# Ordering of the GpSimd setup instructions in the front phase (silu_wide, pick, hand-over to the weight-split loop)

A Trainium2 kernel in raw Bass, reviewed for correctness before it was run.

## The reference

~~~python
import math
import jax, jax.numpy as jnp
from jax import lax
import numpy as np
D_MODEL = 1024
BATCH = 1
SEQ = 1024
DEPTH = 2
DEC_BATCH = 1
DEC_SEQ = 32
PAST_LEN = 2048
CHUNK = 64
EPS = 1e-6
DH = 64
H_A = D_MODEL // (2 * DH)
A_W = H_A * DH
H_I = 8
D_I = 64
K_TOP = 256
QBLK = 64
N_BUCKETS = 32
T5_MAX_DIST = 1024
DK_B = 128
DV_B = 128
H_B = D_MODEL // (2 * DV_B)
B_KW = H_B * DK_B
B_VW = H_B * DV_B
H_C = D_MODEL // DH
C_W = H_C * DH
C_BACK = 8
C_WIN = C_BACK * CHUNK
REL_CLIP = 128
D_FF = ((-(-8 * D_MODEL // 3) + 255) // 256) * 256
N_EVEN = (DEPTH + 1) // 2
N_ODD = DEPTH // 2
EVEN_SIZES = (A_W, A_W, A_W, H_I * D_I, D_I, H_I, B_KW, B_KW, B_VW, B_VW)
EVEN_IN = sum(EVEN_SIZES)
kernel_name = "hybrid_streaming_dsa_hgrn2_chunkband"
F32 = jnp.float32
def _split(z, sizes):
    out, off = [], 0
    for s in sizes:
        out.append(z[..., off:off + s])
        off += s
    return out
def _rmsnorm(x, g):
    xf = x.astype(F32)
    y = xf * lax.rsqrt(jnp.mean(xf * xf, axis=-1, keepdims=True) + EPS)
    return (y * g.astype(F32)).astype(x.dtype)
def _adaln(c, w_ada, b_ada):
    mod = jnp.einsum('bd,de->be', jax.nn.silu(c), w_ada) + b_ada
    return jnp.split(mod, 6, axis=-1)
def _modulate(x, g, shift, scale):
    return _rmsnorm(x, g) * (1 + scale[:, None]) + shift[:, None]
def _swiglu(h, wg, wu, wd):
    a = jnp.einsum('btd,df->btf', h, wg)
    b = jnp.einsum('btd,df->btf', h, wu)
    return jnp.einsum('btf,fd->btd', jax.nn.silu(a) * b, wd)
def _t5_bucket(rel):
    nb = N_BUCKETS // 2
    max_exact = nb // 2
    base = jnp.where(rel > 0, nb, 0)
    n = jnp.abs(rel)
    large = max_exact + (jnp.log(jnp.maximum(n, 1).astype(F32) / max_exact)
                         / math.log(T5_MAX_DIST / max_exact) * (nb - max_exact)).astype(jnp.int32)
    large = jnp.minimum(large, nb - 1)
    return base + jnp.where(n < max_exact, n, large)
def _dsa_attend(q, qi, wi, k, v, ki, q_pos, k_pos, t5_table, k_sel):
    B, T = q.shape[:2]
    blk = min(QBLK, T)
    nb = T // blk
    def blocks(a):
        return jnp.moveaxis(a.reshape(B, nb, blk, *a.shape[2:]), 1, 0)
    k_chunk = k_pos // CHUNK
    def one_block(xs):
        qb, qib, wb, pb = xs
        s = jnp.einsum('bthd,bsd->bths', qib, ki).astype(F32) * (D_I ** -0.5)
        score = jnp.einsum('bth,bths->bts', wb.astype(F32) * (H_I ** -0.5), jax.nn.relu(s))
        q_chunk = pb // CHUNK
        adm = k_chunk[None, :] <= q_chunk[:, None]
        score = jnp.where(adm[None], score, -jnp.inf)
        _, idx = lax.top_k(score, k_sel)
        ks = jax.vmap(lambda kk, ii: kk[ii])(k, idx)
        vs = jax.vmap(lambda vv, ii: vv[ii])(v, idx)
        sel_pos = k_pos[idx]
        valid = (sel_pos // CHUNK) <= q_chunk[None, :, None]
        bias = t5_table[_t5_bucket(sel_pos - pb[None, :, None])]
        logits = (jnp.einsum('bthd,btkhd->bhtk', qb, ks).astype(F32) * (DH ** -0.5)
                  + jnp.moveaxis(bias, -1, 1).astype(F32))
        logits = jnp.where(valid[:, None], logits, -jnp.inf)
        p = jax.nn.softmax(logits, axis=-1)
        return jnp.einsum('bhtk,btkhd->bthd', p.astype(vs.dtype), vs)
    out = lax.map(one_block, (blocks(q), blocks(qi), blocks(wi), q_pos.reshape(nb, blk)))
    return jnp.moveaxis(out, 0, 1).reshape(B, T, H_A, DH)
def _hgrn2_chunk(S0, xs):
    q, k, v, g = xs
    T = q.shape[1]
    G = jnp.cumsum(g, axis=1)
    causal = jnp.tril(jnp.ones((T, T), dtype=bool))[None, :, :, None, None]
    decay = jnp.exp(jnp.where(causal, G[:, :, None] - G[:, None, :], -jnp.inf))
    att = jnp.einsum('bthk,btshk,bshk->bhts', q, decay, k)
    o = (jnp.einsum('bhts,bshv->bthv', att, v)
         + jnp.einsum('bthk,bhkv->bthv', q * jnp.exp(G), S0))
    G_end = G[:, -1]
    S = (jnp.exp(G_end)[..., None] * S0
         + jnp.einsum('bshk,bshv->bhkv', k * jnp.exp(G_end[:, None] - G), v))
    return S, o
def _hgrn2_scan(S0, q, k, v, g):
    B, T = q.shape[:2]
    blk = min(CHUNK, T)
    n = T // blk
    def to_chunks(a):
        return jnp.moveaxis(a.reshape(B, n, blk, *a.shape[2:]), 1, 0)
    S, o = lax.scan(_hgrn2_chunk, S0, (to_chunks(q), to_chunks(k), to_chunks(v), to_chunks(g)))
    return S, jnp.moveaxis(o, 0, 1).reshape(B, T, H_B, DV_B)
def _even_mixer(h, k_past, v_past, ki_past, S0, q_pos, k_pos, k_sel,
                w_in, w_out, t5_table, lb, g_norm):
    B, T = h.shape[:2]
    z = jnp.einsum('btd,de->bte', h, w_in)
    qa, ka, va, qi, ki, wi, qb, fb, ib, gb = _split(z, EVEN_SIZES)
    qa = qa.reshape(B, T, H_A, DH)
    ka = ka.reshape(B, T, H_A, DH)
    va = va.reshape(B, T, H_A, DH)
    qi = qi.reshape(B, T, H_I, D_I)
    if k_past is None:
        k_all, v_all, ki_all = ka, va, ki
    else:
        k_all = jnp.concatenate([k_past.astype(ka.dtype), ka], axis=1)
        v_all = jnp.concatenate([v_past.astype(va.dtype), va], axis=1)
        ki_all = jnp.concatenate([ki_past.astype(ki.dtype), ki], axis=1)
    oa = _dsa_attend(qa, qi, wi, k_all, v_all, ki_all, q_pos, k_pos, t5_table, k_sel)
    qh = jax.nn.silu(qb.astype(F32)).reshape(B, T, H_B, DK_B)
    f = lb + (1.0 - lb) * jax.nn.sigmoid(fb.astype(F32))
    kh = (1.0 - f).reshape(B, T, H_B, DK_B)
    gh = jnp.log(f).reshape(B, T, H_B, DK_B)
    vh = ib.astype(F32).reshape(B, T, H_B, DV_B)
    S, ob = _hgrn2_scan(S0.astype(F32), qh, kh, vh, gh)
    ob = ob * lax.rsqrt(jnp.mean(ob * ob, axis=-1, keepdims=True) + EPS)
    ob = ob.reshape(B, T, B_VW) * g_norm.astype(F32) * jax.nn.silu(gb.astype(F32))
    mix = jnp.concatenate([oa.reshape(B, T, A_W), ob.astype(oa.dtype)], axis=-1)
    return jnp.einsum('bte,ed->btd', mix, w_out), ka, va, ki, S
def _band_attend(q, k, v, q_pos, k_pos, rel_table):
    rel = jnp.clip(q_pos[:, None] - k_pos[None, :], -REL_CLIP, REL_CLIP) + REL_CLIP
    bias = jnp.moveaxis(rel_table[rel], -1, 0).astype(F32)
    logits = jnp.einsum('bthd,bshd->bhts', q, k).astype(F32) * (DH ** -0.5) + bias[None]
    logits = jnp.where((k_pos >= 0)[None, None, None, :], logits, -jnp.inf)
    p = jax.nn.softmax(logits, axis=-1)
    return jnp.einsum('bhts,bshd->bthd', p.astype(v.dtype), v)
def _chunk_band_prompt(q, k, v, rel_table):
    B, T = q.shape[:2]
    n = T // CHUNK
    pad = ((0, 0), (C_WIN, 0), (0, 0), (0, 0))
    kp = jnp.pad(k, pad)
    vp = jnp.pad(v, pad)
    qc = jnp.moveaxis(q.reshape(B, n, CHUNK, H_C, DH), 1, 0)
    def one_chunk(xs):
        qn, ci = xs
        start = ci * CHUNK
        kb = lax.dynamic_slice_in_dim(kp, start, C_WIN + CHUNK, axis=1)
        vb = lax.dynamic_slice_in_dim(vp, start, C_WIN + CHUNK, axis=1)
        q_pos = start + jnp.arange(CHUNK)
        k_pos = start - C_WIN + jnp.arange(C_WIN + CHUNK)
        return _band_attend(qn, kb, vb, q_pos, k_pos, rel_table)
    out = lax.map(one_chunk, (qc, jnp.arange(n)))
    return jnp.moveaxis(out, 0, 1).reshape(B, T, H_C, DH)
def _odd_project(h, w_in):
    B, T = h.shape[:2]
    z = jnp.einsum('btd,de->bte', h, w_in)
    q, k, v = _split(z, (C_W, C_W, C_W))
    return q.reshape(B, T, H_C, DH), k.reshape(B, T, H_C, DH), v.reshape(B, T, H_C, DH)
def setup_inputs(seed: int = 0) -> dict:
    key = jax.random.key(seed)
    ks = jax.random.split(key, 26)
    def nrm(k, shape, s):
        return jax.random.normal(k, shape, F32) * s
    c_buf = min(C_WIN, PAST_LEN)
    return {
        "x_prompt": nrm(ks[0], (BATCH, SEQ, D_MODEL), 1.0),
        "x_sample": nrm(ks[1], (DEC_BATCH, DEC_SEQ, D_MODEL), 1.0),
        "c_prompt": nrm(ks[2], (BATCH, D_MODEL), 1.0),
        "c_sample": nrm(ks[3], (DEC_BATCH, D_MODEL), 1.0),
        "cache_a_k": nrm(ks[4], (N_EVEN, DEC_BATCH, PAST_LEN, H_A, DH), 1.0),
        "cache_a_v": nrm(ks[5], (N_EVEN, DEC_BATCH, PAST_LEN, H_A, DH), 1.0),
        "cache_a_kidx": nrm(ks[6], (N_EVEN, DEC_BATCH, PAST_LEN, D_I), 1.0),
        "state_b": nrm(ks[7], (N_EVEN, DEC_BATCH, H_B, DK_B, DV_B), 0.5),
        "cache_c_k": nrm(ks[8], (N_ODD, DEC_BATCH, c_buf, H_C, DH), 1.0),
        "cache_c_v": nrm(ks[9], (N_ODD, DEC_BATCH, c_buf, H_C, DH), 1.0),
        "w_ada": nrm(ks[10], (DEPTH, D_MODEL, 6 * D_MODEL), 0.3 * D_MODEL ** -0.5),
        "b_ada": nrm(ks[11], (DEPTH, 6 * D_MODEL), 0.02),
        "norm_mix": 1.0 + nrm(ks[12], (DEPTH, D_MODEL), 0.05),
        "norm_ffn": 1.0 + nrm(ks[13], (DEPTH, D_MODEL), 0.05),
        "norm_final": 1.0 + nrm(ks[14], (D_MODEL,), 0.05),
        "w_in_even": nrm(ks[15], (N_EVEN, D_MODEL, EVEN_IN), D_MODEL ** -0.5),
        "w_out_even": nrm(ks[16], (N_EVEN, A_W + B_VW, D_MODEL), (A_W + B_VW) ** -0.5),
        "t5_table": nrm(ks[17], (N_BUCKETS, H_A), 0.5),
        "lb_logits": nrm(ks[18], (N_EVEN + 1, B_KW), 0.5),
        "norm_b_out": 1.0 + nrm(ks[19], (N_EVEN, B_VW), 0.05),
        "w_in_odd": nrm(ks[20], (N_ODD, D_MODEL, 3 * C_W), D_MODEL ** -0.5),
        "w_out_odd": nrm(ks[21], (N_ODD, C_W, D_MODEL), C_W ** -0.5),
        "rel_table_c": nrm(ks[22], (N_ODD, 2 * REL_CLIP + 1, H_C), 0.5),
        "w_ffn_gate": nrm(ks[23], (DEPTH, D_MODEL, D_FF), D_MODEL ** -0.5),
        "w_ffn_up": nrm(ks[24], (DEPTH, D_MODEL, D_FF), D_MODEL ** -0.5),
        "w_ffn_down": nrm(ks[25], (DEPTH, D_FF, D_MODEL), D_FF ** -0.5),
    }
def reference(x_prompt, x_sample, c_prompt, c_sample, cache_a_k, cache_a_v, cache_a_kidx, state_b,
              cache_c_k, cache_c_v, w_ada, b_ada, norm_mix, norm_ffn, norm_final, w_in_even, w_out_even,
              t5_table, lb_logits, norm_b_out, w_in_odd, w_out_odd, rel_table_c,
              w_ffn_gate, w_ffn_up, w_ffn_down):
    Bp, T = x_prompt.shape[:2]
    Bs, Ts = x_sample.shape[:2]
    P = cache_a_k.shape[2]
    c_buf = cache_c_k.shape[2]
    lb_all = jnp.cumsum(jax.nn.softmax(lb_logits.astype(F32), axis=0), axis=0)
    pos_p = jnp.arange(T)
    pos_s = P + jnp.arange(Ts)
    kpos_s = jnp.arange(P + Ts)
    cpos_s = jnp.concatenate([P - c_buf + jnp.arange(c_buf), pos_s])
    ksel_p = min(K_TOP, T // 4)
    ksel_s = min(K_TOP, (P + Ts) // 4)
    c_keep = min(C_WIN, T)
    xp, xs = x_prompt, x_sample
    akp, avp, aip, bsp, ckp, cvp = [], [], [], [], [], []
    aks, avs, ais, bss, cks, cvs = [], [], [], [], [], []
    for l in range(DEPTH):
        sh1p, sc1p, g1p, sh2p, sc2p, g2p = _adaln(c_prompt, w_ada[l], b_ada[l])
        sh1s, sc1s, g1s, sh2s, sc2s, g2s = _adaln(c_sample, w_ada[l], b_ada[l])
        hp = _modulate(xp, norm_mix[l], sh1p, sc1p)
        hs = _modulate(xs, norm_mix[l], sh1s, sc1s)
        if l % 2 == 0:
            e = l // 2
            lb = lb_all[e]
            mp, ka, va, ki, S = _even_mixer(hp, None, None, None, jnp.zeros((Bp, H_B, DK_B, DV_B), F32),
                                            pos_p, pos_p, ksel_p, w_in_even[e], w_out_even[e],
                                            t5_table, lb, norm_b_out[e])
            akp.append(ka); avp.append(va); aip.append(ki); bsp.append(S)
            ms, ka, va, ki, S = _even_mixer(hs, cache_a_k[e], cache_a_v[e], cache_a_kidx[e], state_b[e],
                                            pos_s, kpos_s, ksel_s, w_in_even[e], w_out_even[e],
                                            t5_table, lb, norm_b_out[e])
            aks.append(ka); avs.append(va); ais.append(ki); bss.append(S)
        else:
            o = l // 2
            q, k, v = _odd_project(hp, w_in_odd[o])
            op = _chunk_band_prompt(q, k, v, rel_table_c[o])
            mp = jnp.einsum('bte,ed->btd', op.reshape(Bp, T, C_W), w_out_odd[o])
            ckp.append(k[:, T - c_keep:]); cvp.append(v[:, T - c_keep:])
            q, k, v = _odd_project(hs, w_in_odd[o])
            k_all = jnp.concatenate([cache_c_k[o].astype(k.dtype), k], axis=1)
            v_all = jnp.concatenate([cache_c_v[o].astype(v.dtype), v], axis=1)
            osm = _band_attend(q, k_all, v_all, pos_s, cpos_s, rel_table_c[o])
            ms = jnp.einsum('bte,ed->btd', osm.reshape(Bs, Ts, C_W), w_out_odd[o])
            cks.append(k); cvs.append(v)
        xp = xp + g1p[:, None] * mp
        xs = xs + g1s[:, None] * ms
        hp = _modulate(xp, norm_ffn[l], sh2p, sc2p)
        hs = _modulate(xs, norm_ffn[l], sh2s, sc2s)
        xp = xp + g2p[:, None] * _swiglu(hp, w_ffn_gate[l], w_ffn_up[l], w_ffn_down[l])
        xs = xs + g2s[:, None] * _swiglu(hs, w_ffn_gate[l], w_ffn_up[l], w_ffn_down[l])
    y_prompt = _rmsnorm(xp, norm_final)
    y_sample = _rmsnorm(xs, norm_final)
    a_k_p = jnp.stack(akp); a_v_p = jnp.stack(avp); a_kidx_p = jnp.stack(aip); b_state_p = jnp.stack(bsp)
    c_k_p = jnp.stack(ckp); c_v_p = jnp.stack(cvp)
    a_k_s = jnp.stack(aks); a_v_s = jnp.stack(avs); a_kidx_s = jnp.stack(ais); b_state_s = jnp.stack(bss)
    c_k_s = jnp.stack(cks); c_v_s = jnp.stack(cvs)
    return (y_prompt, y_sample, a_k_p, a_v_p, a_kidx_p, b_state_p, c_k_p, c_v_p,
            a_k_s, a_v_s, a_kidx_s, b_state_s, c_k_s, c_v_s)
_drawn_inputs = setup_inputs
def setup_inputs(seed=0):
    import zlib
    import numpy as np
    out = dict(_drawn_inputs(seed))
    spreads = {}
    factors = {'cache_a_k': 5.438,
     'cache_a_v': 4.295,
     'cache_a_kidx': 4.522,
     'cache_c_k': 5.286,
     'cache_c_v': 4.239,
     'norm_ffn': 4.753,
     't5_table': 8.0,
     'norm_b_out': 8.0,
     'rel_table_c': 7.034}
    for name, (base, spread) in spreads.items():
        noise = np.random.default_rng([zlib.crc32(name.encode()), seed]).standard_normal(out[name].shape)
        drawn = base * np.exp(spread * noise) if base else spread * noise
        out[name] = __import__('jax').numpy.asarray(drawn.astype(out[name].dtype))
    for name, factor in factors.items():
        out[name] = (out[name] * factor).astype(out[name].dtype)
    return out
~~~

## The kernel before

This version failed with a data race:

~~~text
RaceCondition: Serialization hazard (Pool instruction with Q7 core 0 reading SBUF partitions 32-47 then Pool instruction with Q7 core 2 reading SBUF partitions 32-47): the earlier instruction is Pool instruction #26 and engine Pool is only synchronized with Pool instructions through #24 when the current instruction issues; two Q7 cores both reading, or both writing, the same 16 SBUF partitions at the same time can corrupt data and hang the Pool engine (seen on trn2 hardware). Make the Pool engine wait for the earlier instruction's completion before it issues the current one.
Earlier instruction:
I-788 :  PL TensorCopy out=[dt.float32@f_pick_set+64:[[2, 32], [1, 2]]] in=[dt.float32@ident_set+4128:[[128, 32], [1, 2]]]  update:S[f_pick]++1
Current instruction:
I-792 :  PL TensorCopy wait:S[f_w_in0]>=48 out=[dt.float32r@f_w0_hi_set:[[2048, 128], [1, 2048]]] in=[dt.float32@f_raw0_set:[[2048, 128], [1, 2048]]]  update:S[f_w_hi]++1
~~~

Parts that the change does not touch are left out, as marked.

~~~python
from contextlib import ExitStack
import numpy as np
import concourse.bass as bass
from concourse import mybir
F32 = mybir.dt.float32
I32 = mybir.dt.int32
I16 = mybir.dt.int16
BF16 = mybir.dt.bfloat16
F32R = mybir.dt.float32r
ACT = mybir.ActivationFunctionType
ALU = mybir.AluOpType
AX_X = mybir.AxisListType.X
P = 128
D = 1024
KD = D // P
T = 1024
S = 32
N = T + S
PAST = 2048
EPS = 1e-6
DH = 64
HA = 8
HC = 16
HB = 4
KTOP = 256
FF = 2816
KF = FF // P
CHUNK = 64
BACK = 8 * CHUNK
TILES = T // P
THIRD = N // 3
THIRDS = [(t * THIRD, (t + 1) * THIRD) for t in range(3)]
SPANS = [(0, THIRD, 0), (THIRD, 2 * THIRD, 0), (2 * THIRD, T, 0), (T, N, 1)]
MASKED = -1e30
OUT_OF_REACH = -3.0e38
SIGN = -2 ** 31
# ... lines 37 to 40 left out
BAND_KEYS = BACK + P
REL = 128
BAND_LEN = 768
SKEW_A, SKEW_C, SKEW_S = T + P - 1, BAND_KEYS + P - 1, PAST + S + S - 1
class Tools:
    def __init__(self, nc):
        self.nc, self.stack, self.sems = nc, ExitStack(), []
    def sb(self, name, shape, dt=F32):
        return self.stack.enter_context(self.nc.sbuf_tensor(name, shape, dt))
    def ps(self, name, shape, dt=F32):
        return self.stack.enter_context(self.nc.psum_tensor(name, shape, dt))
    def sem(self, name):
        self.sems.append(self.nc.alloc_semaphore(name))
# ... lines 54 to 80 left out
START = 1
# ... lines 82 to 90 left out
ADA_GROUP = 4
ADA_GROUPS = 2 * 6 * KD // ADA_GROUP
ADA_FIRST = 2 * KD // ADA_GROUP
# ... lines 94 to 258 left out
TRUNK_PARTS = [4, 4, 4, 4, 3, 3]
assert sum(TRUNK_PARTS) == KF
PART_MAX = max(TRUNK_PARTS)
THIRD_SPANS = [SPANS[0:1], SPANS[1:2], SPANS[2:4]]
TOK_WIDE = 256
TOK_TILES = [(lo, min(lo + P, N)) for lo in range(0, N, P)]
# ... lines 265 to 656 left out
SAMPLE_KEYS = PAST + S
SAMPLE_AT = score_offset(TILES)
def choosing(m, score, mask_sample_dram, room):
    rows = [(P, score_offset(i), P * (i + 1)) for i in range(2, TILES)] + [(S, SAMPLE_AT, SAMPLE_KEYS)]
    R = len(rows)
    least, flip, trial, keep = (m.sb(f"choose_{x}", [P, R], I32) for x in ("least", "flip", "trial", "keep"))
    bits = m.sb("choose_bits", [P, 31], I32)
    count, wanted = m.sb("choose_count", [P, R]), m.sb("choose_wanted", [P, R])
    space = room[:].rearrange("p a n -> p (a n)")
    half = SAMPLE_KEYS // 2
    marks = [space[:, b * half:(b + 1) * half].bitcast(BF16) for b in range(2)]
    ranks = space[:, 2 * half:3 * half].bitcast(I16)
    ready, counted, kept = m.sem("choose_trial"), m.sem("choose_counted"), m.sem("choose_kept")
    updated, marked, matched = m.sem("choose_updated"), m.sem("choose_marked"), m.sem("choose_matched")
    masked, stored = m.sem("mask_ready"), m.sem("mask_stored")
    def count_rows(dve, r, compare, bound):
        for j, (p, at, width) in enumerate(rows):
            n = R * r + j
            if n >= 2:
                dve.wait_ge(marked, n - 1)
            last = dve.tensor_scalar(marks[n % 2][0:p, 0:width], score[0:p, at:at + width], bound(p, j), 0.0, compare,
                                     ALU.add, accum_out=count[0:p, j:j + 1]).then_inc(marked, 1)
        dve.wait_ge(marked, R * (r + 1))
    def choose(dve):
        dve.memset(count[:], 0.0)
        for r in range(31):
            dve.memset(bits[:, r:r + 1], 1 << (30 - r))
        count_rows(dve, 0, ALU.is_ge, lambda p, j: 0.0)
        dve.tensor_scalar(keep[:], count[:], float(KTOP), -1.0, ALU.is_ge, ALU.mult).then_inc(kept, 1)
        dve.wait_ge(kept, 1)
        dve.tensor_scalar(least[:], keep[:], SIGN, None, ALU.bitwise_and)
        dve.tensor_scalar(flip[:], keep[:], -1, SIGN, ALU.bitwise_xor, ALU.bitwise_or).then_inc(updated, 1)
        bound = lambda p, j: trial[0:p, j:j + 1].bitcast(F32)
        for r in range(31):
            dve.wait_ge(updated, r + 1)
            dve.scalar_tensor_tensor(out=trial[:], in0=least[:], scalar=bits[:, r:r + 1], in1=flip[:],
                                     op0=ALU.bitwise_or, op1=ALU.bitwise_xor).then_inc(ready, 1)
            dve.wait_ge(ready, r + 1)
            count_rows(dve, r + 1, ALU.is_ge, bound)
            dve.tensor_scalar(keep[:], count[:], float(KTOP), -1.0, ALU.is_ge, ALU.mult).then_inc(kept, 1)
            dve.wait_ge(kept, r + 2)
            dve.scalar_tensor_tensor(out=least[:], in0=keep[:], scalar=bits[:, r:r + 1], in1=least[:],
                                     op0=ALU.bitwise_and, op1=ALU.bitwise_or).then_inc(updated, 1)
        dve.wait_ge(updated, 32)
        dve.tensor_tensor(trial[:], least[:], flip[:], ALU.bitwise_xor).then_inc(ready, 1)
        dve.wait_ge(ready, 32)
        count_rows(dve, 32, ALU.is_gt, bound)
        dve.tensor_scalar(wanted[:], count[:], -1.0, float(KTOP), ALU.mult, ALU.add).then_inc(kept, 1)
        dve.wait_ge(kept, 33)
        for j, (p, at, width) in enumerate(rows):
            own, equal, rank = score[0:p, at:at + width], marks[j % 2][0:p, 0:width], ranks[0:p, 0:width]
            dve.tensor_scalar(equal, own, bound(p, j), None, ALU.is_equal).then_inc(matched, 1)
            dve.wait_ge(matched, 4 * j + 1)
            dve.tensor_tensor_scan(rank, equal, equal, 0.0, ALU.add, ALU.max).then_inc(matched, 1)
            dve.wait_ge(matched, 4 * j + 2)
            dve.scalar_tensor_tensor(out=equal, in0=rank, scalar=wanted[0:p, j:j + 1], in1=equal,
                                     op0=ALU.is_le, op1=ALU.mult).then_inc(matched, 1)
            dve.wait_ge(matched, 4 * j + 3)
            dve.scalar_tensor_tensor(out=equal, in0=own, scalar=bound(p, j), in1=equal,
                                     op0=ALU.is_gt, op1=ALU.add).then_inc(matched, 1)
            dve.wait_ge(matched, 4 * j + 4)
            dve.tensor_scalar(own, equal, -1.0, -MASKED, ALU.add, ALU.mult).then_inc(masked, 1)
            if j:
                dve.wait_ge(masked, j)
        for i in range(2):
            end = score_offset(i + 1)
            dve.memset(score[:, score_offset(i):end], 0.0).then_inc(masked, 1)
            dve.wait_ge(masked, R + 1 + i)
            dve.memset(score[0:CHUNK, end - CHUNK:end], MASKED)
    def store(sp):
        sp.wait_ge(masked, R)
        sp.dma_start(mask_sample_dram, score[0:S, SAMPLE_AT:SAMPLE_AT + SAMPLE_KEYS]).then_inc(stored, 16)
        sp.wait_ge(stored, 16)
    return choose, store
FRONT_TOKENS = 2 * P
FRONT_CHUNKS = [KI] + list(range(QI, QI + 4)) + list(range(QB, QB + 8)) + list(range(KA, KA + 4)) + \
    list(range(QA, QA + 4)) + list(range(GB, GB + 4))
ADA_REST = range(ADA_FIRST, ADA_GROUPS)
class FrontPlan:
    def __init__(self):
        pairs = [tuple(FRONT_CHUNKS[n:n + 2]) for n in range(0, Z0_CHUNKS, 2)]
        units = [("z", p) for p in pairs]
        self.units = units[:7] + [("tok", 2), ("tok", 3)] + units[7:] + [("tok", 0), ("tok", 1)]
        self.steps = []
        for u, (kind, what) in enumerate(self.units):
            if kind == "tok":
                self.steps += [(u, kind, what, t) for t in range(len(TOK_TILES))]
            else:
                self.steps += [(u, kind, a, t) for a in range(len(what)) for t in range(3)]
        self.last_step = {u: s for s, (u, _, _, _) in enumerate(self.steps)}
        self.first_step = {u: s for s, (u, _, _, _) in reversed(list(enumerate(self.steps)))}
        self.index = []
        for i in range(2, TILES):
            n = P * (i + 1)
            wide = n if n <= 512 else n // 2
            self.index += [(i, P, c, "own", lo, wide, score_offset(i) + lo) for c in range(4) for lo in range(0, n, wide)]
        for lo in range(0, PAST, 1024):
            self.index += [(TILES, S, c, "past", lo + of, 512, SAMPLE_AT + lo + of) for c in range(4) for of in (0, 512)]
        self.index += [(TILES, S, c, "own", T, S, SAMPLE_AT + PAST) for c in range(4)]
        self.index_from = 16
        self.beside = {}
        for n in range(0, len(self.index), 2):
            s, k = divmod(n // 2, KD // 2)
            self.beside[self.index_from + s, 2 * k + 1] = (n, n + 1)
        self.index_until = self.index_from + (len(self.index) // 2 - 1) // (KD // 2)
        self.ada = {}
        items = [(what, g) for g in range(len(ADA_REST)) for what in ("half0", "half1", "turn")]
        for n, item in enumerate(items):
            self.ada[self.index_until + 1 + n] = item
        assert self.index_until + 1 + len(items) < len(self.steps)
    def chunk(self, s):
        u, kind, a, t = self.steps[s]
        return self.units[u][1][a] if kind == "z" else None
def front_phase(nc, io, moving, score, c):
    plan = FrontPlan()
    units, steps = plan.units, plan.steps
    with Tools(nc) as m:
        raw = [m.sb(f"f_raw{b}", [P, 2 * KD * P]) for b in range(2)]
        w = [Halves(m, f"f_w{b}", [P, 2 * KD * P]) for b in range(2)]
        stage = [m.sb(f"f_stage{b}", [P, THIRD]) for b in range(3)]
        q = m.sb("f_q", [P, 4, N - FRONT_TOKENS])
        ki, ki_low = m.sb("f_ki", [P, N]), m.sb("f_ki_low", [P, N])
        past = m.sb("f_past", [P, PAST])
        relu = [m.sb(f"f_relu{b}", [P, 2, 512]) for b in range(2)]
        w_index = m.sb("f_w_index", [P, TILES + 1, HA])
        ada_w = [m.sb(f"f_ada_w{b}", [P, 2, KD, P]) for b in range(2)]
        silu_wide = m.sb("f_silu_wide", [P, KD, 32])
        ada_rows = m.sb("f_ada_rows", [P, ADA_GROUP, P])
        pick = m.sb("f_pick", [P, 2])
        acc = [m.ps(f"f_acc{b}", [P, 512]) for b in range(3)]
        dots = [m.ps(f"f_dots{b}", [P, 2, 512]) for b in range(2)]
        ada_acc = m.ps("f_ada_acc", [P, 512])
        w_in = [m.sem(f"f_w_in{b}") for b in range(2)]
        w_hi, w_ready, step_done, copied = (m.sem(f"f_{x}") for x in ("w_hi", "w_ready", "step", "copied"))
        stored = [m.sem(f"f_stored{b}") for b in range(3)]
        ki_stored, ki_low_in, past_in = m.sem("f_ki_stored"), m.sem("f_ki_low_in"), m.sem("f_past_in")
        turned, w_scaled = m.sem("f_turned"), m.sem("f_w_scaled")
        dots_ready, relu_ready, scored = m.sem("f_dots"), m.sem("f_relu"), m.sem("f_scored")
        silu_zero, silu_set, pick_zero, pick_set = (m.sem(f"f_{x}") for x in ("silu_zero", "silu_set", "pick_zero", "pick"))
        ada_in = [m.sem(f"f_ada_in{b}") for b in range(2)]
        ada_half, ada_copied, ada_turned, ada_added = (
            m.sem(f"f_ada_{x}") for x in ("half", "copied", "turned", "added"))
        lines_out = m.sem("f_lines_out")
        choose, store_mask = choosing(m, score, io["mask_s"], q)
        block = m.block(start=False)
        stored_steps = [s for s in range(len(steps)) if plan.chunk(s) not in range(QI, KI + 1)]
        store_no = {s: n for n, s in enumerate(stored_steps)}
        def blocks_view(tile):
            return tile[:].rearrange("p (a k n) -> p a k n", a=2, k=KD)
        def wide_view(tile):
            return tile[:].rearrange("p (k n) -> p k n", k=KD)
        @block.sync
        def _(sp):
            def weights(u):
                kind, what = units[u]
                b = u % 2
                if u >= 2:
                    sp.wait_ge(w_ready, u - 1)
                if kind == "tok":
                    at, of = divmod(TOK_WIDE * what, 512)
                    for half in (slice(0, KD // 2), slice(KD // 2, KD)):
                        sp.dma_start(wide_view(raw[b])[:, half, :], io["wt0"][at][:, half, of:of + TOK_WIDE]
                                     ).then_inc(w_in[b], 16)
                    return
                for a, chunk in enumerate(what):
                    dst = blocks_view(raw[b])[:, a]
                    if chunk == KI:
                        sp.dma_start(dst[:, :, 0:DH], io["w0"][KI][:, :, 0:DH]).then_inc(w_in[b], 16)
                        sp.dma_start(dst[:, :, DH:P], io["wt0"][2][:, :, 0:DH]).then_inc(w_in[b], 16)
                    else:
                        sp.dma_start(dst, io["w0"][chunk]).then_inc(w_in[b], 16)
            def ada_weights(n):
                g, half = divmod(n, 2)
                if n >= 2:
                    sp.wait_ge(ada_half, n - 1)
                sp.dma_start(ada_w[half][:], io["w_ada"][ADA_REST[g]][:, 2 * half:2 * half + 2]).then_inc(ada_in[half], 16)
            weights(0)
            weights(1)
            sp.dma_start(past[:], io["ki_past"]).then_inc(past_in, 16)
            halves = 0
            for u in range(2, len(units)):
                weights(u)
                if u == 3:
                    for name, line, heads, rows, first, length in (
                            ("skew_a", "t5_line", HA, P, T5_LEN - SKEW_A, SKEW_A),
                            ("skew_s", "t5_line", HA, S, 0, SKEW_S),
                            ("skew_c", "rel_line", HC, P, 0, SKEW_C)):
                        sp.dma_start(io[name].rearrange("h (p n) -> h p n", p=rows),
                                     io[line][:, first:first + length].unsqueeze(1).to_broadcast([heads, rows, length])
                                     ).then_inc(lines_out, 16)
                until = plan.first_step[u]
                while halves < 2 * len(ADA_REST) and halves < 2 + sum(
                        item[0] != "turn" for s, item in plan.ada.items() if s < until):
                    ada_weights(halves)
                    halves += 1
            store_mask(sp)
            sp.wait_ge(lines_out, 48)
        @block.gpsimd
        def _(pool):
            pool.memset(silu_wide[:], 0.0).then_inc(silu_zero, 1)
            pool.wait_ge(silu_zero, 1)
            pool.tensor_copy(silu_wide[:, :, 0:2], c.silu_c[:]).then_inc(silu_set, 1)
            pool.memset(pick[:], 0.0).then_inc(pick_zero, 1)
            pool.wait_ge(pick_zero, 1)
            for j in range(4):
                rows = slice(32 * j, 32 * j + 32)
                pool.tensor_copy(pick[rows, :], c.ident[rows, 32 * j:32 * j + 2]).then_inc(pick_set, 1)
            ins = [0, 0]
            for u, (kind, what) in enumerate(units):
                b = u % 2
                ins[b] += 2 if kind == "tok" else len(what) + (KI in what)
                n = 2 * KD * P if kind == "tok" else len(what) * KD * P
                pool.wait_ge(w_in[b], 16 * ins[b])
                if u >= 2:
                    pool.wait_ge(step_done, plan.last_step[u - 2] + 1)
                pool.tensor_copy(w[b].hi[:, 0:n], raw[b][:, 0:n]).then_inc(w_hi, 1)
                pool.wait_ge(w_hi, u + 1)
                pool.tensor_tensor(w[b].lo[:, 0:n], raw[b][:, 0:n], w[b].hi[:, 0:n].bitcast(F32), ALU.subtract
                                   ).then_inc(w_ready, 1)
        @block.tensor
        def _(pe):
            def index_unit(n):
                i, rows, pair, src, lo, wide, at = plan.index[n]
                cols = slice(P * i - FRONT_TOKENS, P * i - FRONT_TOKENS + rows)
                if n == 0:
                    pe.wait_ge(copied, plan.index_from - 1)
                    pe.wait_ge(ki_low_in, 16)
                if src == "past":
                    pe.wait_ge(past_in, 16)
                if n >= 2:
                    pe.wait_ge(relu_ready, n - 1)
                for hd in range(2):
                    half = slice(DH * hd, DH * hd + DH)
                    keys = past if src == "past" else (ki_low if hd else ki)
                    done = pe.matmul(dots[n % 2][0:rows, hd, 0:wide], q[half, pair, cols], keys[half, lo:lo + wide],
                                     start=True, stop=True)
                done.then_inc(dots_ready, 1)
            def ada_item(what, g):
                if what == "turn":
                    pe.wait_ge(ada_copied, g + 1)
                    if g == 0:
                        pe.wait_ge(pick_set, 4)
                    for j in range(ADA_GROUP):
                        done = pe.matmul(ada_acc[:, 2 * j:2 * j + 2], ada_rows[:, j, :], pick[:], start=True, stop=True)
                    done.then_inc(ada_turned, 1)
                    return
                half = int(what == "half1")
                pe.wait_ge(ada_in[half], 16 * (g + 1))
                if half == 0:
                    if g == 0:
                        pe.wait_ge(silu_set, 1)
                        pe.wait_ge(w_scaled, 1)
                    else:
                        pe.wait_ge(ada_added, g)
                for j in range(2):
                    for k in range(KD):
                        part = slice(32 * (k % 4), 32 * (k % 4) + 32)
                        at = P * (2 * half + j)
                        done = pe.matmul(ada_acc[part, at:at + P], silu_wide[:, k, :], ada_w[half][:, j, k, :],
                                         start=k < 4, stop=k >= 4)
                done.then_inc(ada_half, 1)
            for s, (u, kind, a, t) in enumerate(steps):
                b = u % 2
                if s == plan.first_step[u]:
                    pe.wait_ge(w_ready, u + 1)
                if s >= 3:
                    pe.wait_ge(copied, s - 2)
                if kind == "tok":
                    lo, hi = TOK_TILES[t]
                    w_hi_v, w_lo_v = wide_view(w[b].hi), wide_view(w[b].lo)
                else:
                    lo, hi = THIRDS[t]
                    w_hi_v, w_lo_v = blocks_view(w[b].hi)[:, a], blocks_view(w[b].lo)[:, a]
                for k in range(KD):
                    if kind == "tok":
                        done = passes(pe, acc[s % 3][0:hi - lo, 0:TOK_WIDE], moving.hi[:, k, lo:hi], moving.lo[:, k, lo:hi],
                                      w_hi_v[:, k, :], w_lo_v[:, k, :], k == 0, k == KD - 1)
                    else:
                        done = passes(pe, acc[s % 3][:, 0:THIRD], w_hi_v[:, k, :], w_lo_v[:, k, :],
                                      moving.hi[:, k, lo:hi], moving.lo[:, k, lo:hi], k == 0, k == KD - 1)
                    if k == KD - 1:
                        done.then_inc(step_done, 1)
                    for n in plan.beside.get((s, k), ()):
                        index_unit(n)
                if s == 5:
                    pe.wait_ge(copied, 3)
                    for i in range(TILES + 1):
                        lo, hi = TOK_TILES[i]
                        done = pe.transpose(ada_acc[0:hi - lo, HA * i:HA * i + HA], ki[DH:DH + HA, lo:hi],
                                            c.ident[DH:DH + HA, DH:DH + HA])
                    done.then_inc(turned, 1)
                if s in plan.ada:
                    ada_item(*plan.ada[s])
        @block.scalar
        def _(act):
            def relus(n):
                i, rows, pair, src, lo, wide, at = plan.index[n]
                act.wait_ge(dots_ready, n + 1)
                if n >= 2:
                    act.wait_ge(scored, 2 * n - 2)
                act.activation(relu[n % 2][0:rows, :, 0:wide], dots[n % 2][0:rows, :, 0:wide], ACT.Relu,
                               scale=DH ** -0.5).then_inc(relu_ready, 1)
            def ada_item(what, g):
                if what == "half1":
                    act.wait_ge(ada_half, 2 * g + 2)
                    act.activation(ada_rows[:].rearrange("p j n -> p (j n)"), ada_acc[:], ACT.Copy).then_inc(ada_copied, 1)
                elif what == "turn":
                    act.wait_ge(ada_turned, g + 1)
                    modf = c.mod[:].rearrange("p l j k s -> p (l j k) s")
                    for j in range(ADA_GROUP):
                        at = ADA_REST[g] * ADA_GROUP + j
                        done = act.activation(modf[:, at, :], ada_acc[:, 2 * j:2 * j + 2], ACT.Identity,
                                              bias=c.b_ada[:, at:at + 1])
                    done.then_inc(ada_added, 1)
            def evacuate(s):
                u, kind, a, t = steps[s]
                act.wait_ge(step_done, s + 1)
                chunk = plan.chunk(s)
                if s in store_no:
                    n = store_no[s]
                    if n >= 3:
                        act.wait_ge(stored[n % 3], 16 * (n // 3))
                if kind == "tok":
                    lo, hi = TOK_TILES[t]
                    act.activation(stage[n % 3][0:hi - lo, 0:TOK_WIDE], acc[s % 3][0:hi - lo, 0:TOK_WIDE], ACT.Copy
                                   ).then_inc(copied, 1)
                    act.wait_ge(copied, s + 1)
                    act.dma_start(io["zt0"][lo:hi, TOK_WIDE * a:TOK_WIDE * (a + 1)], stage[n % 3][0:hi - lo, 0:TOK_WIDE]
                                  ).then_inc(stored[n % 3], 16)
                    return
                lo, hi = THIRDS[t]
                if chunk == KI:
                    act.activation(ki[:, lo:hi], acc[s % 3][:, 0:THIRD], ACT.Copy).then_inc(copied, 1)
                    if t == 2:
                        act.wait_ge(copied, s + 1)
                        act.dma_start(ki_low[DH:P, :], ki[0:DH, :]).then_inc(ki_low_in, 16)
                        act.dma_start(io["z0"][KI], ki[:]).then_inc(ki_stored, 16)
                elif chunk in range(QI, QI + 4):
                    first = max(lo, FRONT_TOKENS)
                    act.activation(q[:, chunk - QI, first - FRONT_TOKENS:hi - FRONT_TOKENS],
                                   acc[s % 3][:, first - lo:THIRD], ACT.Copy).then_inc(copied, 1)
                else:
                    act.activation(stage[n % 3][:], acc[s % 3][:, 0:THIRD], ACT.Copy).then_inc(copied, 1)
                    act.wait_ge(copied, s + 1)
                    act.dma_start(io["z0"][chunk][:, lo:hi], stage[n % 3][:]).then_inc(stored[n % 3], 16)
            for s in range(len(steps)):
                for k in range(KD):
                    for n in plan.beside.get((s, k), ()):
                        relus(n)
                evacuate(s)
                if s in plan.ada:
                    ada_item(*plan.ada[s])
            act.wait_ge(ki_stored, 16)
            for r in range(3):
                act.wait_ge(stored[r], 16 * ((len(stored_steps) - r + 2) // 3))
        @block.vector
        def _(dve):
            dve.wait_ge(turned, 1)
            dve.tensor_scalar(w_index[:, 0:TILES, :], ada_acc[:, 0:HA * TILES].rearrange("p (i h) -> p i h", h=HA),
                              HA ** -0.5, None, ALU.mult)
            dve.tensor_scalar(w_index[0:S, TILES, :], ada_acc[0:S, HA * TILES:HA * TILES + HA], HA ** -0.5, None, ALU.mult
                              ).then_inc(w_scaled, 1)
            dve.wait_ge(w_scaled, 1)
            first = {}
            for n, (i, rows, pair, src, lo, wide, at) in enumerate(plan.index):
                dve.wait_ge(relu_ready, n + 1)
                out = score[0:rows, at:at + wide]
                for hd in range(2):
                    by = w_index[0:rows, i, 2 * pair + hd:2 * pair + hd + 1]
                    if pair == hd == 0:
                        dve.tensor_scalar(out, relu[n % 2][0:rows, hd, 0:wide], by, None, ALU.mult).then_inc(scored, 1)
                    else:
                        dve.wait_ge(scored, 2 * n + hd if hd else 2 * first[at] + 2)
                        dve.scalar_tensor_tensor(out=out, in0=relu[n % 2][0:rows, hd, 0:wide], scalar=by, in1=out,
                                                 op0=ALU.mult, op1=ALU.add).then_inc(scored, 1)
                first[at] = n
            dve.wait_ge(scored, 2 * len(plan.index))
            for i in range(2, TILES):
                end = score_offset(i + 1)
                dve.memset(score[0:CHUNK, end - CHUNK:end], OUT_OF_REACH)
            choose(dve)
def prompt_attention_phase(nc, name, io, z, q0, k0, vt, v0, skew, width, heads, back, mask, ident, mix):
    pairs = heads // 2
    units = 2 * TILES
    keys = [P * min(i + 1, (back or TILES) + 1) for i in range(TILES)]
    with Tools(nc) as m:
        q = [m.sb(f"{name}_q{b}", [P, 2, T]) for b in range(2)]
        k = [m.sb(f"{name}_k{b}", [P, T]) for b in range(2)]
        v = [m.sb(f"{name}_v{b}", [P, TILES, P]) for b in range(2)]
        bias = [m.sb(f"{name}_bias{b}", [P, 2, width]) for b in range(2)]
        extra = [m.sb(f"{name}_extra{a}", [P, T]) for a in range(2)] if mask is not None else None
        prob = [m.sb(f"{name}_prob{a}", [P, max(keys)]) for a in range(4)]
        probT = [m.sb(f"{name}_probT{a}", [P, max(keys)]) for a in range(2)]
        top, ntop, total, inv = (m.sb(f"{name}_{x}", [P, 2 * units]) for x in ("max", "nmax", "sum", "inv"))
        o = [m.sb(f"{name}_o{a}", [P, P]) for a in range(2)]
        oT = [m.sb(f"{name}_oT{b}", [P, T]) for b in range(2)]
        dots = [m.ps(f"{name}_dots{a}", [P, 1024]) for a in range(2)]
        turn = [m.ps(f"{name}_turn{g}", [P, 512]) for g in range(2)]
        ops = m.ps(f"{name}_out", [P, 512])
        oTps = m.ps(f"{name}_outT", [P, 512])
        loaded = [m.sem(f"{name}_in{b}") for b in range(2)]
        halves_zero = m.sem(f"{name}_halves_zero")
        band_masked = [m.sem(f"{name}_band{b}") for b in range(2)]
        dots_ready, extra_ready, logits, ntop_ready = (m.sem(f"{name}_{x}") for x in ("dots", "extra", "logits", "nmax"))
        prob_ready, inv_ready, o_ready, oT_ready = (m.sem(f"{name}_{x}") for x in ("prob", "inv", "o", "outT"))
        turned = [m.sem(f"{name}_turned{g}") for g in range(2)]
        probT_ready = [m.sem(f"{name}_probT{g}") for g in range(2)]
        out_ready = [m.sem(f"{name}_out{b}") for b in range(2)]
# ... lines 1065 to 1067 left out
        U = len(all_units)
# ... lines 1069 to 1245 left out
def sample_attention_phase(nc, name, io, z, q0, k0, vt, v0, k_past, v_past, past, skew, length, shift, heads, mask_dram,
# ... lines 1247 to 1252 left out
    with Tools(nc) as m:
# ... lines 1254 to 1298 left out
        IN = 16 * 10
# ... lines 1300 to 1408 left out
LEVELS = 7
def recurrence_phase(nc, io, consts, o):
    ident = consts.ident
    TP = (TILES + 1) * P
    W = HB * P
    ALL = LEVELS + 2
    TO_END, FROM_START = LEVELS, LEVELS + 1
# ... lines 1416 to 1645 left out
def recurrence_out_phase(nc, io, consts, o, mix):
    ident = consts.ident
    TC = TILES + 1
# ... lines 1649 to 1721 left out
def build_program(nc, io):
    def dram(name, shape):
        io[name] = nc.dram_tensor(f"scratch_{name}", shape, F32, kind="Internal").ap()
# ... lines 1725 to 1809 left out
_OUTS = [("z0", (Z0_CHUNKS, P, N)), ("zt0", (N, 1024 + HA)), ("z1", (Z1_CHUNKS, P, N)), ("zt1", (N, 1024)),
         ("state_p", (HB, P, P)), ("state_s", (HB, P, P)), ("yT", (P, KD, N))]
def kernel(**inputs):
# ... lines 1813 to 1816 left out
    for name, a in arrays_of(inputs).items():
        arrays[f"in_{name}_dram"] = a = np.ascontiguousarray(a)
        io[name] = nc.dram_tensor(f"in_{name}_dram", a.shape, mybir.dt.from_np(a.dtype), kind="ExternalInput").ap()
    for name, shape in _OUTS:
        io[name] = nc.dram_tensor(f"out_{name}_dram", shape, F32, kind="ExternalOutput").ap()
# ... lines 1822 to 1839 left out
~~~

## The change

The front phase uses GpSimd to zero-pad the conditioning vector into `silu_wide`, to build the selection matrix `pick` from four 32-row pieces of the identity, and then to split each weight unit into `hi` and `lo` parts. The change makes GpSimd wait for its own setup instructions: for the `silu_wide` copy before `pick` is cleared, and for each `pick` copy before the next Pool instruction issues. Copies that start at partition 32, 64 or 96 are then complete before a 128-partition instruction touches the same partitions.

~~~diff
--- before.py
+++ after.py
@@ -855,13 +855,15 @@
         def _(pool):
             pool.memset(silu_wide[:], 0.0).then_inc(silu_zero, 1)
             pool.wait_ge(silu_zero, 1)
             pool.tensor_copy(silu_wide[:, :, 0:2], c.silu_c[:]).then_inc(silu_set, 1)
+            pool.wait_ge(silu_set, 1)
             pool.memset(pick[:], 0.0).then_inc(pick_zero, 1)
             pool.wait_ge(pick_zero, 1)
             for j in range(4):
                 rows = slice(32 * j, 32 * j + 32)
                 pool.tensor_copy(pick[rows, :], c.ident[rows, 32 * j:32 * j + 2]).then_inc(pick_set, 1)
+                pool.wait_ge(pick_set, j + 1)
             ins = [0, 0]
             for u, (kind, what) in enumerate(units):
                 b = u % 2
                 ins[b] += 2 if kind == "tok" else len(what) + (KI in what)
~~~

## The check

The check is the build for the chip, then a run in the instruction-level simulator with its race detector on. The run must end, and the outputs must be finite and agree with the reference within bounds. The ways it can end:

A. it passes
B. a data race: two accesses to the same memory (SBUF, PSUM or DRAM) that nothing orders, a PSUM bank conflict among them
C. a semaphore race: a wait that different increments can meet, or an increment or clear that is not ordered with a wait and can change what the wait sees
D. deadlock or hang: instructions wait on each other for ever, whether the build finds the cycle, the simulator stops, or the run times out
E. NaN or inf turns up in an output or on the way
F. wrong values: finite, but they differ from the reference by more than the check allows
G. a read of memory that was never written or still holds another tile's data, or an access out of bounds
H. the build refuses the kernel: no space, an operand or instruction that the hardware rules do not allow, or a check of the builder such as low-precision accumulation
I. the chip stops the program with an error

## The review, before the run

**Pool against Pool.** The tool message shows that cores are counted from an instruction's start partition. The `j=1` copy has core 0 reading partitions 32-47, and the full-width `w[0].hi` copy has core 2 reading them. The Trainium skill's GPSIMD Engine Reference says that consecutive Pool instructions are no barrier between cores.

In the old code Pool was synchronized only through the `pick` memset (#24), by `pool.wait_ge(pick_zero, 1)`. The copies `j=0..3` are #25 to #28. Now `pool.wait_ge(pick_set, j + 1)` follows each, so the last wait (4) covers all four before the unit loop. This closes `j=2` and `j=3` too, which would have conflicted in the same way.

The memset, where core 2 writes 32-47, is ordered before the `j=1` copy by `pick_zero`. The `silu_set` wait is not needed for that chain but is harmless.

**Unit loop.** Both instructions span 128 partitions from partition 0, so core k always meets its own 16 partitions. Between `hi` and `lo` stands `pool.wait_ge(w_hi, u + 1)`. The next unit uses the other buffer. Reuse of `w[b]` waits for `plan.last_step[u - 2] + 1`, and reuse of `raw[b]` waits for `w_ready >= u - 1`.

**Counts.** `silu_set` gets one increment, waited at 1 by Pool and PE. `pick_set` gets four, waited at 1, 2, 3, 4 by Pool and at 4 by PE. Each new wait follows its own increment on the same queue, so none can block.

**The adaln path that uses these tiles.**
- There are 111 steps and 60 index items. The index work runs in steps 16 to 23, and the 60 ada items take steps 24 to 83.
- `ada_w[half]` refill waits for `ada_half >= n - 1`, which is item n-2. SP issues it only when that item lies before `first_step[u]`, and the weights of the units up to there are already queued. No cycle results.
- `ada_acc` has one order: `w_scaled`, half0 and half1, `ada_half 2g+2`, ScalarE copy, `ada_copied`, turn, `ada_turned`, bias add, `ada_added`, next half0. PE and ScalarE are never on that bank together.
- Accumulation: `start=k < 4` opens one group in each 32-row quadrant, and k=4..7 adds to it. The skill's PSUM page gives the cleared region as bank times quadrant, so the four groups do not clear one another. The clear by j=1 comes after j=0 is finished.
- `pick[32q+s, s] = 1`, so the turn sums the four quadrants for each of the two conditioning columns. The other rows come from zeros in `silu_wide`. All 128 x 512 of `ada_acc` is written before the full copy.

**Index path.** `relu` and `dots` alternate with waits `2n - 2` and `n - 1`. `scored` ends at 120, equal to `2 * len(plan.index)`. The first index unit waits for `copied >= 15`, which covers `QI+3` at steps 12 to 14. `ki_low[0:64]` is never written and never read. `choose` reuses `q` only after all 60 units are scored. Its three regions need 3120 of the 3200 words.

**PSUM and space.** Banks are 3 + 4 + 1 = 8. No tile, shape or dtype changes, so the build result should stand.

**Numerics.** The change moves no data differently.

**Least trusted place.** The old run stopped at an early Pool instruction, so that run says nothing about Pool work in the later phases, most of which is left out. Names such as `halves_zero` and `band_masked` in the attention phase suggest memsets on half the partitions. Memsets of 64 rows from partition 0 or 64 use cores 0-3 on disjoint partitions and do not conflict among themselves. A full-width Pool instruction next to one that starts at 64 would repeat the hazard unless something waits. Nothing visible shows such a pair.

Chances: A 74%, B 14%, C 2%, D 2%, E 1%, F 4%, G 1%, H 1%, I 1%.

Forecast: A

## The result

The version failed with a data race.

~~~text
RaceCondition: Single-core race (core 0)
READ(score) without proper synchronization with prior op WRITE(score) which is DVE instruction #200, but this READ is only synchronized with DVE instructions through #199.
Prior Instruction I-5804 : DVE Memset wait:S[f_scored]>=120 out=[dt.float32@score_set+704:[[6688, 64], [1, 64]]] mode=Const constant=4284592614 
Current Instruction I-5842 : DVE TensorScalarPtr out=[dt.bfloat16@f_q_set:[[6400, 128], [1, 384]], dt.float32@choose_count_set:[[7, 128], [1, 1]]] in=[dt.float32@score_set+384:[[6688, 128], [1, 384]], 0, 0] op0=AluOpType.is_ge reverse0=False op1=AluOpType.add reverse1=False apply_transpose=False is_tensor_scalar_addr=False is_scalar_tensor_tensor=False is_tensor_tensor_scan=False negate_second_output=False  update:S[choose_marked]++1
~~~

## The repair

A later version passed the same check. Against the failing version:

~~~diff
--- before.py
+++ after.py
@@ -662,31 +662,32 @@
     least, flip, trial, keep = (m.sb(f"choose_{x}", [P, R], I32) for x in ("least", "flip", "trial", "keep"))
     bits = m.sb("choose_bits", [P, 31], I32)
     count, wanted = m.sb("choose_count", [P, R]), m.sb("choose_wanted", [P, R])
     space = room[:].rearrange("p a n -> p (a n)")
     half = SAMPLE_KEYS // 2
     marks = [space[:, b * half:(b + 1) * half].bitcast(BF16) for b in range(2)]
     ranks = space[:, 2 * half:3 * half].bitcast(I16)
     ready, counted, kept = m.sem("choose_trial"), m.sem("choose_counted"), m.sem("choose_kept")
     updated, marked, matched = m.sem("choose_updated"), m.sem("choose_marked"), m.sem("choose_matched")
-    masked, stored = m.sem("mask_ready"), m.sem("mask_stored")
+    masked, stored, cleared = m.sem("mask_ready"), m.sem("mask_stored"), m.sem("choose_cleared")
     def count_rows(dve, r, compare, bound):
         for j, (p, at, width) in enumerate(rows):
             n = R * r + j
             if n >= 2:
                 dve.wait_ge(marked, n - 1)
             last = dve.tensor_scalar(marks[n % 2][0:p, 0:width], score[0:p, at:at + width], bound(p, j), 0.0, compare,
                                      ALU.add, accum_out=count[0:p, j:j + 1]).then_inc(marked, 1)
         dve.wait_ge(marked, R * (r + 1))
     def choose(dve):
-        dve.memset(count[:], 0.0)
         for r in range(31):
             dve.memset(bits[:, r:r + 1], 1 << (30 - r))
+        dve.memset(count[:], 0.0).then_inc(cleared, 1)
+        dve.wait_ge(cleared, 1)
         count_rows(dve, 0, ALU.is_ge, lambda p, j: 0.0)
         dve.tensor_scalar(keep[:], count[:], float(KTOP), -1.0, ALU.is_ge, ALU.mult).then_inc(kept, 1)
         dve.wait_ge(kept, 1)
         dve.tensor_scalar(least[:], keep[:], SIGN, None, ALU.bitwise_and)
         dve.tensor_scalar(flip[:], keep[:], -1, SIGN, ALU.bitwise_xor, ALU.bitwise_or).then_inc(updated, 1)
         bound = lambda p, j: trial[0:p, j:j + 1].bitcast(F32)
         for r in range(31):
             dve.wait_ge(updated, r + 1)
             dve.scalar_tensor_tensor(out=trial[:], in0=least[:], scalar=bits[:, r:r + 1], in1=flip[:],
@@ -790,19 +791,19 @@
         w_hi, w_ready, step_done, copied = (m.sem(f"f_{x}") for x in ("w_hi", "w_ready", "step", "copied"))
         stored = [m.sem(f"f_stored{b}") for b in range(3)]
         ki_stored, ki_low_in, past_in = m.sem("f_ki_stored"), m.sem("f_ki_low_in"), m.sem("f_past_in")
         turned, w_scaled = m.sem("f_turned"), m.sem("f_w_scaled")
         dots_ready, relu_ready, scored = m.sem("f_dots"), m.sem("f_relu"), m.sem("f_scored")
         silu_zero, silu_set, pick_zero, pick_set = (m.sem(f"f_{x}") for x in ("silu_zero", "silu_set", "pick_zero", "pick"))
         ada_in = [m.sem(f"f_ada_in{b}") for b in range(2)]
         ada_half, ada_copied, ada_turned, ada_added = (
             m.sem(f"f_ada_{x}") for x in ("half", "copied", "turned", "added"))
-        lines_out = m.sem("f_lines_out")
+        lines_out, fenced = m.sem("f_lines_out"), m.sem("f_fenced")
         choose, store_mask = choosing(m, score, io["mask_s"], q)
         block = m.block(start=False)
         stored_steps = [s for s in range(len(steps)) if plan.chunk(s) not in range(QI, KI + 1)]
         store_no = {s: n for n, s in enumerate(stored_steps)}
         def blocks_view(tile):
             return tile[:].rearrange("p (a k n) -> p a k n", a=2, k=KD)
         def wide_view(tile):
             return tile[:].rearrange("p (k n) -> p k n", k=KD)
         @block.sync
@@ -1029,19 +1030,20 @@
                         dve.tensor_scalar(out, relu[n % 2][0:rows, hd, 0:wide], by, None, ALU.mult).then_inc(scored, 1)
                     else:
                         dve.wait_ge(scored, 2 * n + hd if hd else 2 * first[at] + 2)
                         dve.scalar_tensor_tensor(out=out, in0=relu[n % 2][0:rows, hd, 0:wide], scalar=by, in1=out,
                                                  op0=ALU.mult, op1=ALU.add).then_inc(scored, 1)
                 first[at] = n
             dve.wait_ge(scored, 2 * len(plan.index))
             for i in range(2, TILES):
                 end = score_offset(i + 1)
-                dve.memset(score[0:CHUNK, end - CHUNK:end], OUT_OF_REACH)
+                dve.memset(score[0:CHUNK, end - CHUNK:end], OUT_OF_REACH).then_inc(fenced, 1)
+            dve.wait_ge(fenced, TILES - 2)
             choose(dve)
 def prompt_attention_phase(nc, name, io, z, q0, k0, vt, v0, skew, width, heads, back, mask, ident, mix):
     pairs = heads // 2
     units = 2 * TILES
     keys = [P * min(i + 1, (back or TILES) + 1) for i in range(TILES)]
     with Tools(nc) as m:
         q = [m.sb(f"{name}_q{b}", [P, 2, T]) for b in range(2)]
         k = [m.sb(f"{name}_k{b}", [P, T]) for b in range(2)]
         v = [m.sb(f"{name}_v{b}", [P, TILES, P]) for b in range(2)]
~~~

## Which parts matter

Each of these was run through the same check:

- only the part of the repair at lines 671 to 671 (from `masked, stored = m.sem("mask_ready"), m.sem("mask_stored")`) of the failing version: failed with a data race, as before
- only the part of the repair at lines 799 to 799 (from `lines_out = m.sem("f_lines_out")`) of the failing version: failed with a data race, as before
- the repair without its part at lines 681 to 684 (from `dve.memset(count[:], 0.0)`) of the failing version: failed with a data race ("RaceCondition: Single-core race (core 0) / WRITE(choose_count) without proper synchronization with prior op WRITE(choose_count) which is DVE instruction #206, but this WRITE is only synchronized with DVE instructions through #205. / Prior Instruction I-5811 : DVE Memset wait:S[f_fenced]>=6 out=[dt.float32@choose_count_set:[[7, 128], [1, 7]]] mode=Const constant=0 ")
- the repair without its part at lines 1038 to 1038 (from `dve.memset(score[0:CHUNK, end - CHUNK:end], OUT_OF_REACH)`) of the failing version: passed the check

## Why

The fault is a same-engine hand-over on VectorE in the front phase, outside the lines changed. After the index loop, `dve.wait_ge(scored, 2 * len(plan.index))` orders everything scored so far. Then six memsets run, for i = 2 to 7: `dve.memset(score[0:CHUNK, end - CHUNK:end], OUT_OF_REACH)`. None of them increments a semaphore. `choose(dve)` follows with the memset of `count` and 31 memsets of `bits`, again without increments. Then `count_rows` reads `score`.

The message fits the first trip of each loop. The prior instruction carries `wait:S[f_scored]>=120`, so it is the memset right after the wait, i = 2. It starts at column 704, which is `score_offset(3) - CHUNK` = 768 - 64.

The reader starts at column 384, 384 wide, with `is_ge` and bound 0.0. That is r = 0, j = 0, columns 384 to 767. On rows 0-63 the two overlap in columns 704 to 767.

The numbers agree too. I-5804 to I-5809 are the six memsets, I-5810 is `count`, I-5811 to I-5841 are the 31 `bits`, and I-5842 is the reader. Nothing between I-5804 and I-5842 waits, so the reader is synchronized only through #199.

Before its counts, `count_rows` waits only where `n >= 2`, so n = 0 and n = 1 are bare. From n = 2 on, `dve.wait_ge(marked, n - 1)` also covers everything before the first count.

The same reader holds a second race: its `accum_out` writes `count` after an unordered memset of `count`. The run of the repair without lines 681 to 684 shows it. There `f_fenced` covers the score memsets, #200 to #205, and the check then stops on `WRITE(choose_count)` against #206, synchronized through #205.

The part that decides is lines 681 to 684. It puts the `count` memset after the `bits` memsets and adds `.then_inc(cleared, 1)` and `dve.wait_ge(cleared, 1)` before the first count. Together with the declaration of `cleared` at line 671, this settles both races. When VectorE waits for a later VectorE instruction, the checker counts it as synchronized through that instruction, the six score memsets included. This is a real ordering, not a silenced check.

The `fenced` increments and wait at line 1038 are not needed: the repair without them passed. They cure the score race alone and leave the `count` race. The two declarations by themselves (lines 671 and 799) change nothing, and each alone failed as before.

Not settled: whether moving the `count` memset behind the `bits` memsets matters. From the code, an increment and wait at its old place would also cover `score` and `count`, and the later waits on `marked` would cover `bits`. That form was not run.

The reviewed change did its own job, since the run went past the Pool message to this one. The score and `count` lines were the same in the earlier version, whose run had stopped before reporting them.

## On a chip

Probably only the checker objects. The Trainium skill's VectorE page reports stale same-engine reads between consecutive instructions, removed by one intervening VectorE instruction; here 37 instructions stand between the i = 2 memset and its reader, and 31 between the `count` memset and the first accumulator write. No chip run of this kernel is shown, so this is an inference.

## The review in hindsight

The Pool analysis was right, and the Pool hazard did not come back. The miss is in the index path: "`scored` ends at 120, equal to `2 * len(plan.index)`" and "`choose` reuses `q` only after all 60 units are scored."

Both sentences are true, but the check ended at that wait, as if it covered all VectorE work before `choose`. The six memsets of `score` come after the wait and carry no `then_inc`. `count_rows` then reads the same columns, with no wait at n = 0 and n = 1. All of these lines were printed.

The surrounding code also gave a hint, since it orders VectorE against itself elsewhere, as in `dve.wait_ge(w_scaled, 1)`.

A second narrowing was "that run says nothing about Pool work in the later phases". The old run said just as little about VectorE work in this same phase. The place named as least trusted was Pool pairs in code that is left out, while the racing pair stood in the printed front phase.

## What to carry to other kernels

When a run stopped early on one race, its message clears nothing that comes after it. Trace every engine from that point as untested code, also where the change does not touch it.

Look for writes without an increment, such as memsets, between the last wait and the next read or accumulator write on the same engine. On VectorE, program order alone does not satisfy the checker, and loops that skip their first waits (`if n >= 2`) are a likely place. One increment on the last of a run of VectorE memsets, with a wait on it, covered all the earlier ones here.
